# SSD decay matrix: broadcast of the cumulative log-decay through a DRAM scratch tile instead of selection matmuls, with the causal handling moved after the exponential

A Trainium2 kernel in Tile, reviewed for correctness before it was run.

## The reference

~~~python
import jax, jax.numpy as jnp
from jax import lax
import numpy as np
D_MODEL = 1024
BATCH = 1
SEQ = 512
DEPTH = 1
GLA_HEADS = 4
GLA_DK = 128
GLA_DV = 256
GLA_KEY = GLA_HEADS * GLA_DK
GLA_VAL = GLA_HEADS * GLA_DV
GLA_GATE_RANK = 16
GLA_GATE_NORM = 16.0
GLA_CHUNK = 64
SSM_INNER = 2 * D_MODEL
SSM_HEADDIM = 64
SSM_HEADS = SSM_INNER // SSM_HEADDIM
SSM_GROUPS = 4
SSM_HPG = SSM_HEADS // SSM_GROUPS
SSM_STATE = 128
SSM_CONV = 4
SSM_CHUNK = 128
SSM_BC = SSM_GROUPS * SSM_STATE
SSM_XBC = SSM_INNER + 2 * SSM_BC
FFN_HIDDEN = 2816
FFN_CONV = 3
PLE_DIM = 256
EPS = 1e-6
IN_SPLITS = (GLA_KEY, GLA_KEY, GLA_VAL, GLA_VAL, GLA_GATE_RANK,
             SSM_INNER, SSM_XBC, SSM_HEADS, D_MODEL, D_MODEL)
IN_WIDTH = sum(IN_SPLITS)
kernel_name = "hybrid_gla_ssd_gated_merge_block"
def rms_norm(x, gain):
    xf = x.astype(jnp.float32)
    y = xf * lax.rsqrt(jnp.mean(xf * xf, axis=-1, keepdims=True) + EPS)
    return (y * gain.astype(jnp.float32)).astype(x.dtype)
def split_cols(a, sizes):
    idx, s = [], 0
    for n in sizes[:-1]:
        s += n
        idx.append(s)
    return jnp.split(a, idx, axis=-1)
def causal_dwconv(x, w):
    k_width, ch = w.shape
    return lax.conv_general_dilated(
        x, w.astype(x.dtype)[:, None, :], window_strides=(1,),
        padding=[(k_width - 1, 0)], dimension_numbers=('NWC', 'WIO', 'NWC'),
        feature_group_count=ch)
def gla_mixer(q, k, v, g_out, a_lr, w_gate, b_gate, head_norm):
    f32 = jnp.float32
    bsz, seq, _ = q.shape
    H, dk, dv, C = GLA_HEADS, GLA_DK, GLA_DV, GLA_CHUNK
    n = seq // C
    g_log = jax.nn.log_sigmoid((a_lr @ w_gate + b_gate).astype(f32)) / GLA_GATE_NORM
    qf = q.astype(f32).reshape(bsz, n, C, H, dk) * (dk ** -0.5)
    kf = k.astype(f32).reshape(bsz, n, C, H, dk)
    vf = v.astype(f32).reshape(bsz, n, C, H, dv)
    b = jnp.cumsum(g_log.reshape(bsz, n, C, H, dk), axis=2)
    b_last = b[:, :, -1]
    q_t = qf * jnp.exp(b)
    k_t = kf * jnp.exp(-b)
    causal = jnp.tril(jnp.ones((C, C), dtype=bool))
    att = jnp.where(causal, jnp.einsum('bnihd,bnjhd->bnhij', q_t, k_t), 0.0)
    o_intra = jnp.einsum('bnhij,bnjhv->bnihv', att, vf)
    u = jnp.einsum('bnchd,bnchv->nbhdv', kf * jnp.exp(b_last[:, :, None] - b), vf)
    decay = jnp.exp(b_last).transpose(1, 0, 2, 3)
    def step(state, inp):
        dec, u_n = inp
        return dec[..., None] * state + u_n, state
    _, s_prev = lax.scan(step, jnp.zeros((bsz, H, dk, dv), f32), (decay, u))
    o_inter = jnp.einsum('bnihd,nbhdv->bnihv', q_t, s_prev)
    o = (o_intra + o_inter).reshape(bsz, seq, H, dv)
    o = o * lax.rsqrt(jnp.mean(o * o, axis=-1, keepdims=True) + EPS) * head_norm.astype(f32)
    o = o.reshape(bsz, seq, GLA_VAL) * jax.nn.silu(g_out.astype(f32))
    return o.astype(q.dtype)
def ssd_mixer(z, xbc, dt_raw, w_conv, b_conv, dt_bias, a_log, d_skip, out_norm):
    f32 = jnp.float32
    bsz, seq, _ = xbc.shape
    G, J, P, N, L = SSM_GROUPS, SSM_HPG, SSM_HEADDIM, SSM_STATE, SSM_CHUNK
    nc = seq // L
    xbc = jax.nn.silu(causal_dwconv(xbc, w_conv) + b_conv)
    xs, bm, cm = jnp.split(xbc, [SSM_INNER, SSM_INNER + SSM_BC], axis=-1)
    dt = jax.nn.softplus(dt_raw.astype(f32) + dt_bias.astype(f32))
    a_head = -jnp.exp(a_log.astype(f32)).reshape(G, J)
    X = xs.astype(f32).reshape(bsz, nc, L, G, J, P)
    dtc = dt.reshape(bsz, nc, L, G, J)
    Bc = bm.astype(f32).reshape(bsz, nc, L, G, N)
    Cc = cm.astype(f32).reshape(bsz, nc, L, G, N)
    a_cs = jnp.cumsum(dtc * a_head, axis=2)
    Xdt = X * dtc[..., None]
    seg = a_cs[:, :, :, None] - a_cs[:, :, None]
    causal = jnp.tril(jnp.ones((L, L), dtype=bool))[:, :, None, None]
    l_dec = jnp.exp(jnp.where(causal, seg, -jnp.inf))
    scores = jnp.einsum('bclgn,bcsgn->bclsg', Cc, Bc)
    y_diag = jnp.einsum('bclsgj,bcsgjp->bclgjp', scores[..., None] * l_dec, Xdt)
    decay_states = jnp.exp(a_cs[:, :, -1:] - a_cs)
    states = jnp.einsum('bclgn,bclgjp->cbgjpn', Bc, Xdt * decay_states[..., None])
    chunk_decay = jnp.exp(a_cs[:, :, -1]).transpose(1, 0, 2, 3)
    def step(state, inp):
        dec, s_n = inp
        return dec[..., None, None] * state + s_n, state
    _, s_prev = lax.scan(step, jnp.zeros((bsz, G, J, P, N), f32), (chunk_decay, states))
    y_off = jnp.einsum('bclgn,cbgjpn->bclgjp', Cc, s_prev) * jnp.exp(a_cs)[..., None]
    y = y_diag + y_off + X * d_skip.astype(f32).reshape(G, J)[..., None]
    y = y.reshape(bsz, seq, SSM_INNER) * jax.nn.silu(z.astype(f32))
    yg = y.reshape(bsz, seq, G, SSM_INNER // G)
    yg = yg * lax.rsqrt(jnp.mean(yg * yg, axis=-1, keepdims=True) + EPS)
    y = yg.reshape(bsz, seq, SSM_INNER) * out_norm.astype(f32)
    return y.astype(z.dtype)
def setup_inputs(seed: int = 0) -> dict:
    key = jax.random.key(seed)
    ks = jax.random.split(key, 26)
    def nrm(k, shape, scale):
        return jax.random.normal(k, shape, jnp.float32) * scale
    def gain(k, width):
        return 1.0 + nrm(k, (DEPTH, width), 0.02)
    dt0 = jnp.exp(jax.random.uniform(ks[8], (DEPTH, SSM_HEADS), jnp.float32,
                                     np.log(1e-3), np.log(1e-1)))
    return {
        "x": nrm(ks[0], (BATCH, SEQ, D_MODEL), 1.0),
        "p": nrm(ks[1], (DEPTH, BATCH, SEQ, PLE_DIM), 1.0),
        "mixer_norm": gain(ks[2], D_MODEL),
        "w_in": nrm(ks[3], (DEPTH, D_MODEL, IN_WIDTH), D_MODEL ** -0.5),
        "w_gla_gate": nrm(ks[4], (DEPTH, GLA_GATE_RANK, GLA_KEY), GLA_GATE_RANK ** -0.5),
        "b_gla_gate": nrm(ks[5], (DEPTH, GLA_KEY), 0.1),
        "gla_norm": gain(ks[6], GLA_DV),
        "w_ssm_conv": nrm(ks[7], (DEPTH, SSM_CONV, SSM_XBC), SSM_CONV ** -0.5),
        "b_ssm_conv": nrm(ks[9], (DEPTH, SSM_XBC), 0.02),
        "dt_bias": dt0 + jnp.log(-jnp.expm1(-dt0)),
        "a_log": jnp.log(jax.random.uniform(ks[10], (DEPTH, SSM_HEADS), jnp.float32, 1.0, 16.0)),
        "d_skip": 1.0 + nrm(ks[11], (DEPTH, SSM_HEADS), 0.02),
        "ssm_norm": gain(ks[12], SSM_INNER),
        "w_branch_a": nrm(ks[13], (DEPTH, GLA_VAL, D_MODEL), GLA_VAL ** -0.5),
        "w_branch_b": nrm(ks[14], (DEPTH, SSM_INNER, D_MODEL), SSM_INNER ** -0.5),
        "w_out": nrm(ks[15], (DEPTH, D_MODEL, D_MODEL), D_MODEL ** -0.5),
        "ffn_norm": gain(ks[16], D_MODEL),
        "w_ffn_up": nrm(ks[17], (DEPTH, D_MODEL, 2 * FFN_HIDDEN), D_MODEL ** -0.5),
        "w_ffn_conv": nrm(ks[18], (DEPTH, FFN_CONV, FFN_HIDDEN), FFN_CONV ** -0.5),
        "b_ffn_conv": nrm(ks[19], (DEPTH, FFN_HIDDEN), 0.02),
        "w_ffn_down": nrm(ks[20], (DEPTH, FFN_HIDDEN, D_MODEL), FFN_HIDDEN ** -0.5),
        "ple_norm": gain(ks[21], D_MODEL),
        "w_ple_gate": nrm(ks[22], (DEPTH, D_MODEL, D_MODEL), D_MODEL ** -0.5),
        "w_ple_proj": nrm(ks[23], (DEPTH, PLE_DIM, D_MODEL), PLE_DIM ** -0.5),
        "final_norm": 1.0 + nrm(ks[24], (D_MODEL,), 0.02),
    }
def reference(x, p, mixer_norm, w_in, w_gla_gate, b_gla_gate, gla_norm, w_ssm_conv,
              b_ssm_conv, dt_bias, a_log, d_skip, ssm_norm, w_branch_a, w_branch_b,
              w_out, ffn_norm, w_ffn_up, w_ffn_conv, b_ffn_conv, w_ffn_down,
              ple_norm, w_ple_gate, w_ple_proj, final_norm):
    for i in range(DEPTH):
        h = rms_norm(x, mixer_norm[i])
        proj = h @ w_in[i]
        (q, k, v, g_out, a_lr, z, xbc, dt_raw, gate_a, gate_b) = split_cols(proj, IN_SPLITS)
        o_a = gla_mixer(q, k, v, g_out, a_lr, w_gla_gate[i], b_gla_gate[i], gla_norm[i])
        o_b = ssd_mixer(z, xbc, dt_raw, w_ssm_conv[i], b_ssm_conv[i], dt_bias[i],
                        a_log[i], d_skip[i], ssm_norm[i])
        merged = (jax.nn.sigmoid(gate_a) * (o_a @ w_branch_a[i])
                  + jax.nn.sigmoid(gate_b) * (o_b @ w_branch_b[i]))
        x = x + merged @ w_out[i]
        h = rms_norm(x, ffn_norm[i])
        act, lin = jnp.split(h @ w_ffn_up[i], 2, axis=-1)
        act = causal_dwconv(act, w_ffn_conv[i]) + b_ffn_conv[i]
        x = x + (jax.nn.gelu(act) * lin) @ w_ffn_down[i]
        g = jax.nn.sigmoid(rms_norm(x, ple_norm[i]) @ w_ple_gate[i])
        x = x + g * (p[i] @ w_ple_proj[i])
    return rms_norm(x, final_norm)
_first_inputs = setup_inputs
def setup_inputs(seed=0):
    import zlib
    import numpy as np
    out = dict(_first_inputs(seed))
    spreads = {}
    factors = {'mixer_norm': 2.923,
     'b_gla_gate': 4.317,
     'gla_norm': 8.0,
     'b_ssm_conv': 4.062,
     'd_skip': 7.73,
     'ssm_norm': 6.125,
     'ffn_norm': 4.364,
     'b_ffn_conv': 6.443,
     'ple_norm': 8.0,
     'final_norm': 2.852}
    for name, (base, spread) in spreads.items():
        noise = np.random.default_rng([zlib.crc32(name.encode()), seed]).standard_normal(out[name].shape)
        drawn = base * np.exp(spread * noise) if base else spread * noise
        out[name] = __import__('jax').numpy.asarray(drawn.astype(out[name].dtype))
    for name, factor in factors.items():
        out[name] = (out[name] * factor).astype(out[name].dtype)
    return out
_narrow_inputs = setup_inputs
def setup_inputs(seed=0):
    out = dict(_narrow_inputs(seed))
    wider = {'b_ssm_conv': 4.13, 'd_skip': 12.0, 'ssm_norm': 7.29, 'ple_norm': 12.0, 'final_norm': 3.21}
    for name, times in wider.items():
        mean = out[name].mean()
        out[name] = (mean + times * (out[name] - mean)).astype(out[name].dtype)
    return out
_drawn_inputs = setup_inputs
def setup_inputs(seed=0):
    import zlib
    import numpy as np
    out = dict(_drawn_inputs(seed))
    spreads = {}
    factors = {'d_skip': 3.135, 'ple_norm': 6.16}
    for name, (base, spread) in spreads.items():
        noise = np.random.default_rng([zlib.crc32(name.encode()), seed]).standard_normal(out[name].shape)
        drawn = base * np.exp(spread * noise) if base else spread * noise
        out[name] = __import__('jax').numpy.asarray(drawn.astype(out[name].dtype))
    for name, factor in factors.items():
        out[name] = (out[name] * factor).astype(out[name].dtype)
    return out
~~~

## The kernel before

This version passed the check below.

Parts that the change does not touch are left out, as marked.

~~~python
from contextlib import ExitStack
import concourse.bass as bass
import concourse.tile as tile
from concourse import mybir
from concourse.masks import make_identity
from concourse._compat import with_exitstack
F32 = mybir.dt.float32
R = mybir.dt.float32r
AF = mybir.ActivationFunctionType
ALU = mybir.AluOpType
PSUM = bass.MemoryType.PSUM
P = 128
T = 512
NT = 4
D = 1024
KD = 8
EPS = 1e-6
GH = 4
GDV = 256
SG = 4
HPG = 8
FH = 2816
KF = FH // P
OFF_Q, OFF_K, OFF_V, OFF_G, OFF_ALR = 0, 512, 1024, 2048, 3072
OFF_Z = 3088
OFF_X = OFF_Z + 2048
OFF_DT = OFF_X + 3072
OFF_GA = OFF_DT + 32
OFF_GB = OFF_GA + 1024
TCARGS = dict(schedule_with_timeline_sim=True)
# ... lines 31 to 33 left out
def tile_hybrid_block(
    ctx: ExitStack,
    tc: tile.TileContext,
    x,
# ... lines 38 to 54 left out
):
    nc = tc.nc
    V, S, G, TE = nc.vector, nc.scalar, nc.gpsimd, nc.tensor
    cp = ctx.enter_context(tc.tile_pool(name="cp", bufs=1))
    wp = ctx.enter_context(tc.tile_pool(name="wp", bufs=1))
    hp = ctx.enter_context(tc.tile_pool(name="hp", bufs=1))
    rx = ctx.enter_context(ExitStack())
    rp = [rx.enter_context(tc.tile_pool(name="rp", bufs=1)), 2]
    pmm = ctx.enter_context(tc.tile_pool(name="pmm", bufs=1, space=PSUM))
    psm = ctx.enter_context(tc.tile_pool(name="psm", bufs=1, space=PSUM))
    def mm_ps(name):
        return pmm.tile([P, T], F32, tag="mm", name=name, bufs=4)
    def sm_ps(name):
        return psm.tile([P, T], F32, tag="sm", name=name, bufs=4)
    ident = cp.tile([P, P], F32, name="ident")
    make_identity(nc, ident)
    neghalf = cp.tile([P, 4], F32, name="neghalf")
    G.memset(neghalf, -0.5)
    cmask = cp.tile([P, P], F32, name="cmask")
    G.memset(cmask, 1.0)
    G.affine_select(
        out=cmask, in_=cmask, pattern=[[1, P]], compare_op=ALU.is_ge, fill=0.0,
        base=0, channel_multiplier=-1,
    )
    gmask = cp.tile([P, P], F32, name="gmask")
    G.memset(gmask, 1.0)
    G.affine_select(
        out=gmask, in_=gmask, pattern=[[1, P]], compare_op=ALU.is_ge, fill=0.0,
        base=0, channel_multiplier=-1,
    )
    G.memset(gmask[:64, 64:], 0.0)
    sel64 = cp.tile([64, 32], R, name="sel64")
    V.tensor_copy(sel64[0:32, :], ident[0:32, 0:32])
    V.tensor_copy(sel64[32:64, :], ident[32:64, 32:64])
    prm = cp.tile([P, 232], F32, name="prm")
    dsk = cp.tile([P, 32], F32, name="dsk")
    def load_params():
        nc.sync.dma_start(prm, params)
        nc.sync.dma_start(dsk, d_skip.to_broadcast([P, 32]))
    cw = prm[:, 0:96].rearrange("p (n k) -> p n k", k=4)
    cb = prm[:, 96:120]
    ssn = prm[:, 120:136]
    bga = prm[:, 136:140]
    gln = prm[:, 140:142]
    fw = prm[:, 142:208].rearrange("p (n k) -> p n k", k=3)
    fb = prm[:, 208:230]
    dtb = prm[:32, 230:231]
    alog = prm[:32, 231:232]
    def gain_bc(pool, name, src):
        t = pool.tile([P, D], F32, tag="gain", name=name, bufs=1)
        nc.sync.dma_start(t, src.to_broadcast([P, D]))
        return t
    nuid = [0]
# ... lines 108 to 118 left out
    def wload(parts, kt, ncols):
        raw = rp[0].tile([P, kt, ncols], F32, tag="raw", name=f"raw{uid()}", bufs=rp[1])
        c = 0
        for src in parts:
            n = src.shape[1]
            nc.sync.dma_start(
                raw[:, :, c : c + n], src.rearrange("(k p) n -> p k n", p=P)
            )
            c += n
        return raw
    def wsplit(raw, a, b, bufs=4, eng=V):
        u = uid()
        hi = wp.tile([P, a, b], R, tag="whi", name=f"whi{u}", bufs=bufs)
        lo = wp.tile([P, a, b], R, tag="wlo", name=f"wlo{u}", bufs=bufs)
        S.copy(hi, raw)
        eng.tensor_tensor(lo, raw, f32(hi), op=ALU.subtract)
        return hi, lo
    def mm3(ps, lh, ll, rh, rl, first, last):
# ... lines 137 to 139 left out
    def proj_a(srcs, act, nk, emit, halves=False, raws=None):
# ... lines 141 to 163 left out
        while i < len(srcs):
            n = min(len(srcs) - i, 1024 // (nk * P) * 2)
            with ahead():
                raw = wload(srcs[i : i + n], nk, n * P)
# ... lines 168 to 185 left out
            i += n
    def proj_b(src, act, nk, emit, tail=False, split_last=False):
        pss = [mm_ps(f"pb{uid()}") for _ in range(NT)]
        ws = []
        for k0 in range(0, nk, 4):
            n = min(4, nk - k0)
            with ahead():
                raw = wload([src[k0 * P : (k0 + n) * P, :]], n, 512)
                for k1 in range(0, n, 2):
                    ws.append(wsplit(raw[:, k1 : k1 + 2, :], 2, 512))
        nw = len(ws)
        nt = min(nw, 4) if tail else 0
        order = [(i, t) for i in range(nw - nt) for t in range(NT)]
        order += [(i, t) for t in range(NT) for i in range(nw - nt, nw)]
# ... lines 200 to 214 left out
        if split_last:
# ... lines 216 to 218 left out
            for q in range(2):
                ps = pss[t][:, :256] if q == 0 else mm_ps(f"pb{uid()}")[:, :256]
                c = slice(256 * q, 256 * q + 256)
                for k in range(nk):
# ... lines 223 to 229 left out
    STEPS = (
# ... lines 231 to 238 left out
    def combine(pool, g2, ch, cl, j):
        t = pool.tile([P, 4, 256], F32, tag="cmb", name=f"cmb{uid()}", bufs=1)
        a1, a21, a22 = g2[:, :, :256], g2[:, 0, 256:], g2[:, 1, 256:]
        V.tensor_tensor(t[:, 0, :], a22, a21, op=ALU.subtract)
        V.tensor_tensor(t[:, 3, :], t[:, 0, :], a1[:, 0, :], op=ALU.add)
        V.tensor_tensor(t[:, 1, :], a1[:, 0, :], a21, op=ALU.subtract)
        V.tensor_tensor(t[:, 2, :], t[:, 3, :], a1[:, 1, :], op=ALU.subtract)
        for c, src in ((slice(0, 2), a1), (2, a22), (3, t[:, 0, :]), (slice(5, 7), t[:, 1:3, :])):
            S.copy(ch[:, c, j, :], src)
            V.tensor_tensor(cl[:, c, j, :], src, f32(ch[:, c, j, :]), op=ALU.subtract)
        S.activation(ch[:, 4, j, :], t[:, 3, :], AF.Copy, scale=-1.0)
        V.scalar_tensor_tensor(
            out=cl[:, 4, j, :], in0=t[:, 3, :], scalar=-1.0, in1=f32(ch[:, 4, j, :]),
            op0=ALU.mult, op1=ALU.subtract,
        )
    def weights(r, v, parts, kh):
        n = len(parts)
        if n < 3:
            raw = r[parts] = rp[0].tile([P, kh, 512], F32, tag="raw", name=f"raw{uid()}", bufs=rp[1])
            for i, q in enumerate(parts):
                blk = v[int(q[0]) - 1][:, :, 512 * int(q[1]) - 512 : 512 * int(q[1])]
                if i == 0:
                    nc.sync.dma_start(raw, blk)
                else:
                    nc.gpsimd.dma_start(raw, blk, accum_op=ALU.add)
# ... lines 264 to 267 left out
        for k in range(0, kh, 2):
            q = slice(k, min(k + 2, kh))
            G.tensor_tensor(raw[:, q, :], raw[:, q, :], r[more,][:, q, :], op=ALU.add)
        return raw
    def strassen(src, ch, cl, kh, add):
        v = src.rearrange("(k two p) n -> two p k n", two=2, p=P)
        banks, r = {}, {}
        for n, (c, parts, b, th, h, sign) in enumerate(STEPS):
            with ahead():
                raw = r[parts] if parts in r else weights(r, v, parts, kh)
                ws = [wsplit(raw[:, k : min(k + 2, kh), :], min(2, kh - k), 512) for k in range(0, kh, 2)]
            new = b not in banks
            if new:
                banks[b] = [sm_ps(f"s{b}{uid()}") for _ in range(2)]
            for t in range(2):
                ps = banks[b][t]
                tok = slice(t * P, (t + 1) * P)
                for k in range(kh):
                    hi, lo = ws[k // 2]
                    a_h, a_l = ch[:, c, k, tok], cl[:, c, k, tok]
                    TE.matmul(ps, lhsT=a_h, rhs=hi[:, k % 2, :], start=new and k == 0, stop=False, skip_group_check=True)
                    TE.matmul(ps, lhsT=a_h, rhs=lo[:, k % 2, :], start=False, stop=False, skip_group_check=True)
                    TE.matmul(ps, lhsT=a_l, rhs=hi[:, k % 2, :], start=False, stop=k == kh - 1, skip_group_check=True)
                with ahead(50000):
                    add(2 * th + t, h, ps, sign, n)
# ... lines 293 to 296 left out
    class Norm:
        def __init__(self, pool, xt, name, tag="xn", bufs=2):
            self.x = [xt[:, :512], xt[:, 512:]]
            self.name = name
            xn = pool.tile([P, 2, 512], F32, tag=tag, name=name, bufs=bufs)
            self.xn = [xn[:, h, :] for h in range(2)]
            self.ss = cp.tile([P, 4], F32, tag="ss", name=name + "s", bufs=4)
            self.rs = cp.tile([P, 1], F32, tag="rs", name=name + "r", bufs=4)
            self.n = 0
        def square(self, h, a=0, b=512, eng=None):
# ... lines 307 to 311 left out
            else:
                S.activation(self.xn[h][:, a:b], self.x[h][:, a:b], AF.Square, scale=D**-0.5, accum_out=self.ss[:, self.n : self.n + 1])
            self.n += 1
        def gather(self):
# ... lines 316 to 331 left out
        def scaled_gained(self, h, eng):
            if eng is V:
                V.tensor_scalar(out=self.xn[h], in0=self.xn[h], scalar1=self.rs, scalar2=None, op0=ALU.mult)
            else:
                S.activation(self.xn[h], self.xn[h], AF.Copy, scale=self.rs)
            return self.xn[h]
    def transpose_split(xn, dst, t, h, name):
        dh, dl = dst
        tok = slice(t * P, (t + 1) * P)
        ps = sm_ps(f"{name}{h}")
        for k in range(4):
            TE.transpose(ps[:, k * P : (k + 1) * P], xn[:, k * P : (k + 1) * P], ident)
        pv = ps.rearrange("p (k t) -> p k t", k=4)
        S.copy(dh[:, 4 * h : 4 * h + 4, tok], pv)
        V.tensor_tensor(
            dl[:, 4 * h : 4 * h + 4, tok], pv, f32(dh[:, 4 * h : 4 * h + 4, tok]), op=ALU.subtract
        )
    def norm_T(nm, gain, dst, t):
# ... lines 350 to 352 left out
    def new_hT(name):
        return (
            hp.tile([P, KD, T], R, tag="hTh", name=name + "h"),
            hp.tile([P, KD, T], R, tag="hTl", name=name + "l"),
# ... lines 357 to 360 left out
    with tc.tile_pool(name="xin", bufs=1, reuse_waits="tile") as xin:
        with ahead(200000):
            xts = [xin.tile([P, D], F32, name=f"xt{t}") for t in range(NT)]
            raw0 = [rp[0].tile([P, KD, 2 * P], F32, tag="raw", name=f"raw0_{i}", bufs=rp[1]) for i in range(2)]
            def load_x(t):
                nc.sync.dma_start(xts[t], x[t * P : (t + 1) * P, :])
            def load_w(i):
                nc.sync.dma_start(
                    raw0[i // 2][:, :, i % 2 * P : (i % 2 + 1) * P], srcs0[i].rearrange("(k p) n -> p k n", p=P)
                )
# ... lines 371 to 398 left out
                    transpose_split(nms[t].scaled_gained(h, V), hT, t, h, nms[t].name + "T")
            ws0.append(w0(3))
    load_params()
    mx = ctx.enter_context(ExitStack())
    ap_ = mx.enter_context(tc.tile_pool(name="accp", bufs=1, reuse_waits="tile"))
    accb = ap_.tile([P, KD, T], F32, name="accb")
    dx = ExitStack()
    dts = dx.enter_context(tc.tile_pool(name="dts", bufs=1, side="right"))
    alr = dts.tile([48, T], F32, name="alr")
    wgt = dts.tile([48, 512], F32, name="wgt")
    nc.sync.dma_start(wgt[32:48, :], w_gla_gate)
    qt = dts.tile([P, NT, P], F32, name="qt")
    ncsT = dts.tile([P, T], R, name="ncsT")
    cdb = dts.tile([P, NT, 32], F32, name="cdb")
    sx = ExitStack()
    sp = sx.enter_context(tc.tile_pool(name="sp", bufs=1, reuse_waits="tile"))
    sel = sp.tile([P, 2, HPG, P], R, name="sel")
    if True:
        pick = sp.tile([P, 2, P], F32, tag="S", name="pick", bufs=2)
        G.memset(pick, 0.0)
        for v in range(2):
            G.affine_select(
                out=pick[:, v, :], in_=pick[:, v, :], pattern=[[1, P]], compare_op=ALU.not_equal, fill=1.0,
                base=64 - 64 * v, channel_multiplier=-1,
            )
        G.memset(pick[64:65, 0, :64], 0.0)
        G.memset(pick[64:65, 0, 64:], 1.0)
        G.memset(pick[64:65, 1, :], 0.0)
        G.tensor_copy(sel[64:], pick[64:].unsqueeze(2).to_broadcast([64, 2, HPG, P]))
    def heads(ap, c0, g):
        return qt[:, c0, ap + 8 * g : ap + 8 * g + 8].unsqueeze(2).to_broadcast([P, 8, 64])
    def h8(ap):
        return ap.rearrange("p (j d) -> p j d", j=8)
    st = {}
    def ssd_tiles(g):
        Xg = sp.tile([P, NT, 512], F32, tag="Xg", name=f"Xg{g}", bufs=2)
        BT = sp.tile([P, T], F32, tag="BT", name=f"BT{g}", bufs=2)
        CT = sp.tile([P, T], F32, tag="CT", name=f"CT{g}", bufs=2)
        st.setdefault(g, {}).update(X=Xg, BT=BT, CT=CT)
    def ssd_proj(g, lo, hi, halves=False, raws=None):
        Xg, BT, CT = st[g]["X"], st[g]["BT"], st[g]["CT"]
        tiles = [16 + g, 20 + g] + [4 * g + i for i in range(4)]
        def emit(i, ps):
            i += lo
            ct = tiles[i]
            acc = sp.tile([P, T], F32, tag="acc", name=f"acc{ct}", bufs=2)
            S.activation(acc, ps, AF.Identity, scale=cw[:, ct, 3:4], bias=cb[:, ct : ct + 1])
            for s in (1, 2, 3):
                V.scalar_tensor_tensor(
# ... lines 448 to 454 left out
            else:
                S.activation(acc, acc, AF.Silu)
                pt = sm_ps(f"xt_{ct}")
                for c in range(NT):
                    TE.transpose(pt[:, c * P : (c + 1) * P], acc[:, c * P : (c + 1) * P], ident)
                S.copy(Xg[:, :, (i - 2) * P : (i - 1) * P], pt.rearrange("p (c d) -> p c d", c=NT))
        proj_a(
            [w_in[:, OFF_X + ct * P : OFF_X + (ct + 1) * P] for ct in tiles[lo:hi]], hT, KD, emit, halves, raws,
        )
    def ssd_z(g):
        sz = [sp.tile([P, 512], F32, tag="sz", name=f"sz{g}_{t}", bufs=4) for t in range(NT)]
# ... lines 466 to 470 left out
    def ssd_pre(g):
        Xg, BT, CT = st[g]["X"], st[g]["BT"], st[g]["CT"]
        ps = sm_ps(f"bt{g}")
        for c in range(NT):
            TE.transpose(ps[:, c * P : (c + 1) * P], BT[:, c * P : (c + 1) * P], ident)
        Bt = sp.tile([P, NT, P], F32, tag="Bt", name=f"Btok{g}", bufs=1)
        S.copy(Bt, ps.rearrange("p (c n) -> p c n", c=NT))
        ps = sm_ps(f"sc{g}")
        for c in range(NT):
            cc = slice(c * P, (c + 1) * P)
            TE.matmul(ps[:, cc], lhsT=BT[:, cc], rhs=CT[:, cc], start=True, stop=True)
        sc = sp.tile([P, NT, P], F32, tag="sc", name=f"scm{g}", bufs=1)
        V.tensor_tensor(
            sc, ps.rearrange("p (c l) -> p c l", c=NT), cmask.unsqueeze(1).to_broadcast([P, NT, P]), op=ALU.mult
        )
        G.tensor_copy(
            sel[:64], sel64[:, 8 * g : 8 * g + 8].unsqueeze(1).unsqueeze(3).to_broadcast([64, 2, HPG, P])
        )
        Ls = [sp.tile([P, HPG, P], F32, tag="L", name=f"L{g}_{c}", bufs=4) for c in range(NT)]
        for j in range(HPG):
            h = 8 * g + j
            pb = sm_ps(f"bc{h}").rearrange("p (c v l) -> p c v l", c=NT, v=2)
            nv = ncsT.rearrange("p (c v l) -> p c v l", c=NT, v=2)
            for v in range(2):
                TE.matmul(pb[:, :, v, :], lhsT=sel[:, v, j, :], rhs=nv[:, :, v, :], start=True, stop=True)
            for c in range(NT):
                S.activation(
                    Ls[c][:, j, :].rearrange("p (v l) -> p v l", v=2), pb[:, c], AF.Exp, scale=-1.0,
                    bias=qt[:, c, 32 + h : 33 + h],
                )
        st[g].update(Bt=Bt, Ls=Ls, sc=sc)
    def ssd_core(g):
        Xg, CT, Bt, Ls, sc = (st[g][k] for k in ("X", "CT", "Bt", "Ls", "sc"))
        state = None
        if True:
            for c in range(NT):
                L = Ls[c]
                cc = slice(c * P, (c + 1) * P)
                V.tensor_tensor(L, L, sc[:, c : c + 1, :].to_broadcast([P, HPG, P]), op=ALU.mult)
                xdt = sp.tile([P, 512], F32, tag="xdt", name=f"xdt{g}_{c}", bufs=2)
                V.tensor_tensor(h8(xdt), h8(Xg[:, c, :]), heads(0, c, g), op=ALU.mult)
                po = None
                if c > 0:
                    po = sm_ps(f"yo{g}_{c}")
                    TE.matmul(po, lhsT=CT[:, cc], rhs=state, start=True, stop=True)
                py = sm_ps(f"yd{g}_{c}")
                for j in range(HPG):
                    TE.matmul(
                        py[:, j * 64 : (j + 1) * 64], lhsT=L[:, j, :], rhs=xdt[:, j * 64 : (j + 1) * 64],
                        start=True, stop=True,
                    )
                if c < NT - 1:
                    xdc = sp.tile([P, 512], F32, tag="xdc", name=f"xdc{g}_{c}", bufs=2)
                    G.tensor_tensor(h8(xdc), h8(Xg[:, c, :]), heads(96, c, g), op=ALU.mult)
                    pst = sm_ps(f"st{g}_{c}")
                    TE.matmul(pst, lhsT=Bt[:, c, :], rhs=xdc, start=True, stop=True)
                    ns = sp.tile([P, 512], F32, tag="S", name=f"S{g}_{c}", bufs=2)
                    if c == 0:
                        S.copy(ns, pst)
                    else:
                        G.tensor_tensor(
                            h8(ns), h8(state),
                            cdb[:, c, 8 * g : 8 * g + 8].unsqueeze(2).to_broadcast([P, 8, 64]), op=ALU.mult,
                        )
                        V.tensor_tensor(ns, ns, pst, op=ALU.add)
                G.tensor_tensor(
                    h8(Xg[:, c, :]), h8(Xg[:, c, :]),
                    dsk[:, 8 * g : 8 * g + 8].unsqueeze(2).to_broadcast([P, 8, 64]), op=ALU.mult,
                )
                V.tensor_tensor(Xg[:, c, :], Xg[:, c, :], py, op=ALU.add)
                if c > 0:
                    yt = sp.tile([P, 512], F32, tag="yt", name=f"yt{g}_{c}", bufs=2)
# ... lines 543 to 546 left out
    def ssd_gate(g):
        Xg, sz = st[g]["X"], st[g]["sz"]
        ss = cp.tile([P, 4], F32, tag="ss4", name=f"yss{g}", bufs=2)
        rs = cp.tile([P, 4], F32, tag="rs4", name=f"yrs{g}", bufs=2)
# ... lines 551 to 556 left out
        obh = sp.tile([P, 4, T], R, tag="obh", name=f"obh{g}", bufs=1)
        obl = sp.tile([P, 4, T], R, tag="obl", name=f"obl{g}", bufs=1)
        for k in range(4):
            ps = sm_ps(f"ot{g}_{k}")
            for c in range(NT):
                TE.transpose(ps[:, c * P : (c + 1) * P], Xg[:, c, k * P : (k + 1) * P], ident)
            gcol = ssn[:, 4 * g + k : 4 * g + k + 1]
            S.activation(obh[:, k, :], ps, AF.Copy, scale=gcol)
            V.scalar_tensor_tensor(
                out=obl[:, k, :], in0=ps, scalar=gcol, in1=f32(obh[:, k, :]), op0=ALU.mult, op1=ALU.subtract
            )
        st[g]["ob"] = (obh, obl)
    def ssd_branch(g):
        def emit(n, ps):
            if g == 0:
                S.copy(accb[:, n, :], ps)
            else:
                V.tensor_tensor(accb[:, n, :], accb[:, n, :], ps, op=ALU.add)
# ... lines 575 to 578 left out
    ssd_tiles(0)
    ssd_proj(0, 0, 4, True, ws0)
    if True:
        raw = wload([w_in[:, OFF_DT : OFF_DT + 32], w_in[:, OFF_ALR : OFF_ALR + 16]], KD, 48)
        dhi, dlo = wsplit(raw, KD, 48)
        ps = mm_ps("psdt")
        for k in range(KD):
            mm3(ps[:48, :], dhi[:, k, :], dlo[:, k, :], hT[0][:, k, :], hT[1][:, k, :], k == 0, k == KD - 1)
        S.copy(alr[32:48, :], ps[32:48, :])
        go = ahead(60000)
        go.__enter__()
        def tl(tag, name, rows=32):
            return sp.tile([rows, T], F32, tag=tag, name=name, bufs=2)
        xr, ab = tl("xdt", "dt_x"), tl("xdt", "dt_ab")
        s1, s2 = tl("xdc", "dt_s1"), tl("xdc", "dt_s2")
        qq, Q = tl("yt", "dt_q"), tl("yt", "dt_Q", P)
        smask = tl("S", "smask")
        G.memset(smask, 1.0)
        G.memset(smask.rearrange("p (c l) -> p c l", c=NT)[:, :, 0:1], 0.0)
        far = sp.tile([P, 64], F32, tag="S", name="far", bufs=2)
        G.memset(far, 2.0**100)
        G.affine_select(
            out=far, in_=far, pattern=[[-1, 64]], compare_op=ALU.is_ge, fill=0.0, base=-65, channel_multiplier=1,
        )
        G.memset(far[64:65, :], 2.0**100)
        G.tensor_copy(
            ncsT[64:, :].rearrange("p (c l) -> p c l", l=64), far[64:, :].unsqueeze(1).to_broadcast([64, 8, 64])
        )
        ae = cp.tile([32, 1], F32, name="ae")
        S.activation(ae, alog, AF.Exp)
        V.tensor_scalar(out=xr, in0=ps[:32, :], scalar1=dtb, scalar2=None, op0=ALU.add)
        V.scalar_tensor_tensor(out=ab, in0=xr, scalar=-1.0, in1=xr, op0=ALU.mult, op1=ALU.max)
        S.activation(ab, ab, AF.Exp, scale=-1.0)
        V.tensor_scalar(out=s1, in0=ab, scalar1=2.0, scalar2=None, op0=ALU.add)
        V.reciprocal(s1, s1)
        V.tensor_tensor(s1, ab, s1, op=ALU.mult)
        V.tensor_tensor(s2, s1, s1, op=ALU.mult)
        V.tensor_scalar(out=qq, in0=s2, scalar1=1.0 / 15.0, scalar2=None, op0=ALU.mult)
        for k in range(6, 0, -1):
            V.scalar_tensor_tensor(
                out=qq, in0=qq, scalar=1.0 / (2 * k + 1), in1=s2, op0=ALU.add, op1=ALU.mult
            )
        V.scalar_tensor_tensor(out=qq, in0=qq, scalar=1.0, in1=s1, op0=ALU.add, op1=ALU.mult)
        V.tensor_scalar(out=xr, in0=xr, scalar1=0.0, scalar2=None, op0=ALU.max)
        V.scalar_tensor_tensor(out=xr, in0=qq, scalar=2.0, in1=xr, op0=ALU.mult, op1=ALU.add)
        S.copy(Q[0:32, :], xr)
        V.tensor_scalar(out=s1, in0=xr, scalar1=ae, scalar2=None, op0=ALU.mult)
        V.tensor_tensor_scan(out=s2, data0=smask, data1=s1, initial=0.0, op0=ALU.mult, op1=ALU.add)
        S.copy(Q[32:64, :], s2)
        S.copy(ncsT[0:32, :], s2)
        V.tensor_tensor(ab, s2, f32(ncsT[0:32, :]), op=ALU.subtract)
        S.copy(ncsT[32:64, :], ab)
        S.activation(Q[64:96, :], s2, AF.Exp, scale=-1.0)
        s2v = s2.rearrange("p (c l) -> p c l", c=NT)
        V.tensor_tensor(
            s1.rearrange("p (c l) -> p c l", c=NT), s2v, s2v[:, :, P - 1 : P].to_broadcast([32, NT, P]),
            op=ALU.subtract,
        )
        S.activation(s1, s1, AF.Exp)
        V.tensor_tensor(qq, s1, xr, op=ALU.mult)
        S.copy(Q[96:128, :], qq)
        ps = sm_ps("psq")
        for c in range(NT):
            TE.transpose(ps[:, c * P : (c + 1) * P], Q[:, c * P : (c + 1) * P], ident)
        V.tensor_copy(qt, ps.rearrange("p (c q) -> p c q", c=NT))
        ps = sm_ps("pscd")
        TE.matmul(
            ps[:, : NT * 32], lhsT=ident[:, P - 1 : P].to_broadcast([P, P]), rhs=qt[:, :, 64:96],
            start=True, stop=True,
        )
        V.tensor_copy(cdb, ps[:, : NT * 32].rearrange("p (c h) -> p c h", c=NT))
# ... lines 650 to 652 left out
    for g in range(SG):
# ... lines 654 to 661 left out
        if g + 1 < SG:
            ssd_pre(g + 1)
            ssd_proj(g + 1, 4, 6)
    base = tc.cur_priority
    tc.cur_priority = base + 1200
    ssd_branch(SG - 1)
    tc.cur_priority = base
    sx.close()
    gx = ExitStack()
    oap = gx.enter_context(tc.tile_pool(name="oap", bufs=1, reuse_waits="tile"))
    oah = oap.tile([P, KD, T], R, name="oah")
    oal = oap.tile([P, KD, T], R, name="oal")
    bcp = gx.enter_context(tc.tile_pool(name="bcp", bufs=1, reuse_waits="tile"))
    ggx = ExitStack()
    gp = ggx.enter_context(tc.tile_pool(name="gp", bufs=1, reuse_waits="tile"))
    gsm = gp.tile([P, T], F32, name="gsm")
    G.memset(gsm, 1.0)
    G.memset(gsm.rearrange("p (c l) -> p c l", c=8)[:, :, 0:1], 0.0)
    bcum = [bcp.tile([P, T], F32, tag="bc", name=f"bcum{h}", bufs=4) for h in range(GH)]
    v0 = gp.tile([P, NT, 512], F32, tag="v", name="v0", bufs=2)
    gtmp = []
    for h in range(GH):
        ps = sm_ps(f"gg{h}")
        TE.matmul(ps, lhsT=wgt[32:48, h * P : (h + 1) * P], rhs=alr[32:48, :], start=True, stop=True)
        bc = bcum[h]
        e = gp.tile([P, T], F32, tag=f"E{1 + h // 2}", name=f"ge{h}", bufs=2)
        bcol = bga[:, h : h + 1]
        V.tensor_scalar(out=e, in0=ps, scalar1=bcol, scalar2=None, op0=ALU.add)
        V.tensor_scalar(out=bc, in0=e, scalar1=0.0, scalar2=None, op0=ALU.min)
        V.scalar_tensor_tensor(out=e, in0=e, scalar=-1.0, in1=e, op0=ALU.mult, op1=ALU.max)
        S.activation(e, e, AF.Exp, scale=-1.0)
        gtmp.append(e)
    for h in range(GH):
        bc, e = bcum[h], gtmp[h]
        S.activation(e, e, AF.Ln, bias=1.0)
        V.tensor_tensor(e, bc, e, op=ALU.subtract)
        V.tensor_tensor_scan(out=bc, data0=gsm, data1=e, initial=0.0, op0=ALU.mult, op1=ALU.add)
    def c64(ap):
        return ap.rearrange("p (c l) -> p c l", c=8)
    def ev(ap, o):
        return ap.rearrange("p (c two l) -> p c two l", c=4, two=2)[:, :, o, :]
    def gla_pair_proj(hp2):
        qk = [None] * 4
        ex = []
        for hh in range(2):
            h = 2 * hp2 + hh
            bc = bcum[h]
            E1 = gp.tile([P, T], F32, tag="E1", name=f"E1_{h}", bufs=2)
            E2 = gp.tile([P, T], F32, tag="E2", name=f"E2_{h}", bufs=2)
            E3 = gp.tile([P, T], F32, tag="E3", name=f"E3_{h}", bufs=2)
            S.activation(E1, bc, AF.Exp, scale=1.0 / 16.0)
            S.activation(E2, bc, AF.Exp, scale=-1.0 / 16.0)
            V.tensor_tensor(c64(E3), c64(bc)[:, :, 63:64].to_broadcast([P, 8, 64]), c64(bc), op=ALU.subtract)
            S.activation(E3, E3, AF.Exp, scale=1.0 / 16.0)
            ex.append((E1, E2, E3))
        def emit(i, ps):
# ... lines 718 to 728 left out
        for hh in range(2):
            h = 2 * hp2 + hh
            dc = gp.tile([P, 8], F32, tag="dc", name=f"dc{h}", bufs=2)
            V.tensor_copy(dc, c64(ex[hh][0])[:, :, 63])
            d2 = gp.tile([P, 4], F32, tag="d2", name=f"d2{h}", bufs=2)
# ... lines 734 to 736 left out
        v = v0 if hp2 == 0 else gp.tile([P, NT, 512], F32, tag="v", name=f"v{hp2}", bufs=2)
        sg = gp.tile([P, NT, 512], F32, tag="sg", name=f"sg{hp2}", bufs=1)
        proj_b(
            w_in[:, OFF_V + 512 * hp2 : OFF_V + 512 * (hp2 + 1)], hT, KD,
            lambda t, ps: S.copy(v[:, t, :], ps),
        )
        c0 = hp2 * 256
# ... lines 744 to 752 left out
    def gla_core(h, ex, dec, v, sg):
# ... lines 754 to 756 left out
        vc = slice(hh * 256, hh * 256 + 256)
        ps = sm_ps(f"att{h}")
        pc = sm_ps(f"atc{h}")
        for pp in range(4):
            cc = slice(pp * P, (pp + 1) * P)
            TE.matmul(ps[:, cc], lhsT=ktl[:, cc], rhs=qtl[:, cc], start=True, stop=True)
            TE.matmul(
                pc[:64, pp * 64 : (pp + 1) * 64], lhsT=kpr[:, pp * P : pp * P + 64],
                rhs=qtl[:, pp * P + 64 : (pp + 1) * P], start=True, stop=True,
            )
        att = gp.tile([P, 4, P], F32, tag="att", name=f"attT{h}", bufs=1)
        V.tensor_tensor(
            att, ps.rearrange("p (c l) -> p c l", c=4), gmask.unsqueeze(1).to_broadcast([P, 4, P]), op=ALU.mult
        )
        S.copy(att[:64, :, 64:], pc[:64, :256].rearrange("p (c l) -> p c l", c=4))
        qi = gp.tile([P, T], F32, tag="qi", name=f"qi{h}", bufs=1)
        S.copy(ev(qi, 0), ev(qtl, 0))
        V.tensor_tensor(ev(qi, 1), ev(qtl, 1), dv[:, :, 0:1].to_broadcast([P, 4, 64]), op=ALU.mult)
        ks = gp.tile([P, T], F32, tag="ks", name=f"ks{h}", bufs=1)
        S.copy(ev(ks, 1), ev(kpr, 1))
        V.tensor_tensor(ev(ks, 0), ev(kpr, 0), dv[:, :, 1:2].to_broadcast([P, 4, 64]), op=ALU.mult)
        ps = sm_ps(f"kst{h}")
        for pp in range(4):
            cc = slice(pp * P, (pp + 1) * P)
            TE.transpose(ps[:, cc], ks[:, cc], ident)
        kt_ = gp.tile([P, 4, P], F32, tag="kst", name=f"kstok{h}", bufs=1)
        S.copy(kt_, ps.rearrange("p (c d) -> p c d", c=4))
        on = gp.tile([P, 4, 256], F32, tag="on", name=f"on{h}", bufs=1)
        state = None
        for p2 in range(2):
            po = sm_ps(f"o{h}_{p2}")
            ss = cp.tile([P, 2], F32, tag="ss2", name=f"oss{h}_{p2}", bufs=2)
            rs = cp.tile([P, 2], F32, tag="rs2", name=f"ors{h}_{p2}", bufs=2)
            for pi in range(2):
                pp = 2 * p2 + pi
                o = po[:, pi * 256 : (pi + 1) * 256]
                TE.matmul(o, lhsT=att[:, pp, :], rhs=v[:, pp, vc], start=True, stop=pp == 0)
                if pp > 0:
                    TE.matmul(o, lhsT=qi[:, pp * P : (pp + 1) * P], rhs=state, start=False, stop=True)
                if pp < 3:
                    pu = sm_ps(f"u{h}_{pp}")
                    TE.matmul(pu[:, :256], lhsT=kt_[:, pp, :], rhs=v[:, pp, vc], start=True, stop=True)
                    ns = gp.tile([P, 256], F32, tag="gS", name=f"gS{h}_{pp}", bufs=2)
                    if pp == 0:
                        S.copy(ns, pu[:, :256])
                    else:
                        V.scalar_tensor_tensor(
# ... lines 804 to 815 left out
        for f in range(2):
            ps = sm_ps(f"oaT{h}_{f}")
            for pp in range(4):
                TE.transpose(ps[:, pp * P : (pp + 1) * P], on[:, pp, f * P : (f + 1) * P], ident)
            k = 2 * h + f
            S.activation(oah[:, k, :], ps, AF.Copy, scale=gln[:, f : f + 1])
            V.scalar_tensor_tensor(
                out=oal[:, k, :], in0=ps, scalar=gln[:, f : f + 1], in1=f32(oah[:, k, :]),
                op0=ALU.mult, op1=ALU.subtract,
            )
    a0 = gla_pair_proj(0)
# ... lines 827 to 833 left out
    mtp = gx.enter_context(tc.tile_pool(name="mtp", bufs=1, reuse_waits="tile"))
    mth = mtp.tile([P, KD, T], R, name="mth")
    mtl = mtp.tile([P, KD, T], R, name="mtl")
    gates = {}
    def gate_pair(n0):
        def emit(i, ps):
            n, ab = n0 + i % 2, i // 2
            pool, tag = (mtp, "sg") if n0 % 4 else (bcp, "bc")
            s = pool.tile([P, T], F32, tag=tag, name=f"sgt{ab}_{n}", bufs=4)
            S.activation(s, ps, AF.Sigmoid)
            if ab == 1:
                G.tensor_tensor(s, s, accb[:, n, :], op=ALU.mult)
            gates[ab, n] = s
        proj_a(
            [w_in[:, o + (n0 + i) * P : o + (n0 + i + 1) * P] for o in (OFF_GA, OFF_GB) for i in range(2)],
            hT, KD, emit,
        )
    def branch_pair(n0):
        def emit(i, ps):
# ... lines 853 to 855 left out
            V.tensor_tensor(s, s, gates[1, n], op=ALU.add)
            S.copy(mth[:, n, :], s)
            V.tensor_tensor(mtl[:, n, :], s, f32(mth[:, n, :]), op=ALU.subtract)
        proj_a([w_branch_a[:, (n0 + i) * P : (n0 + i + 1) * P] for i in range(2)], (oah, oal), KD, emit)
    gate_pair(0)
# ... lines 861 to 867 left out
    x2p = ctx.enter_context(tc.tile_pool(name="x2p", bufs=1, side="right", reuse_waits="tile"))
    x2 = [x2p.tile([P, D], F32, name=f"x2_{t}") for t in range(NT)]
    for t in range(NT):
        nc.scalar.dma_start(x2[t], x[t * P : (t + 1) * P, :])
    lnp = ctx.enter_context(tc.tile_pool(name="lnp", bufs=1, side="right", reuse_waits="tile"))
    xnp = gx.enter_context(tc.tile_pool(name="xnp", bufs=1, side="right", reuse_waits="tile"))
# ... lines 874 to 895 left out
    rp[:] = fx.enter_context(tc.tile_pool(name="rp2", bufs=1, reuse_waits="tile")), 5
    fax = ExitStack()
    cmp = fax.enter_context(tc.tile_pool(name="cmp", bufs=1, reuse_waits="tile"))
    ch = cmp.tile([P, 7, 4, 256], R, name="ch")
    cl = cmp.tile([P, 7, 4, 256], R, name="cl")
# ... lines 901 to 903 left out
    def up_emit_for(n0):
        def emit(i, ps):
            n = n0 + i % 2
            if i == 0:
                acts[n0] = cmp.tile([P, 2, T], F32, tag="g2", name=f"g2_{n0}", bufs=5)
            acc = acts[n0][:, i % 2, :]
            if i < 2:
                S.activation(acc, ps, AF.Identity, scale=fw[:, n, 2:3], bias=fb[:, n : n + 1])
                for s in (1, 2):
                    V.scalar_tensor_tensor(
# ... lines 914 to 969 left out
    pt = rp[0].tile([P, NT, 256], F32, tag="raw", name="pt", bufs=rp[1])
    nc.sync.dma_start(pt, p.rearrange("(t q) d -> q t d", q=P))
    pTh, pTl = (cmp.tile([P, 2, T], R, tag="g2", name=f"pT{c}", bufs=5) for c in "hl")
# ... lines 973 to 983 left out
    pjs = [rp[0].tile([P, 4, 512], F32, tag="raw", name=f"pj{i}", bufs=rp[1]) for i in range(2)]
# ... lines 985 to 989 left out
    gtp = fx.enter_context(tc.tile_pool(name="gtp", bufs=1, reuse_waits="tile"))
    def piece(name, dt=F32):
        return gtp.tile([P, T], dt, tag="g", name=name, bufs=24)
# ... lines 993 to 1052 left out
def kernel(**inputs):
# ... lines 1054 to 1058 left out
    for name, a in _layout(inputs).items():
        arrays[f"in_{name}_dram"] = a
        args.append(
            nc.dram_tensor(f"in_{name}_dram", a.shape, mybir.dt.from_np(a.dtype), kind="ExternalInput").ap()
        )
    args.append(nc.dram_tensor("out_0_dram", (T, D), F32, kind="ExternalOutput").ap())
# ... lines 1065 to 1069 left out
~~~

## The change

The SSD branch needs, per head and chunk, the matrix exp(s2[s] − s2[l]) with source positions on partitions. Instead of broadcasting the cumulative row with selector matmuls on TensorE and evacuating from PSUM, the code writes the row once to a DRAM tile and reads it back with a partition-broadcast DMA straight into the `L` tiles. The exponential then runs in place, and a fused min-with-1 and multiply by the masked scores takes care of the non-causal half. This frees TensorE time, PSUM slots and the selector constants in SBUF.

~~~diff
--- before.py
+++ after.py
@@ -82,11 +82,8 @@
         out=gmask, in_=gmask, pattern=[[1, P]], compare_op=ALU.is_ge, fill=0.0,
         base=0, channel_multiplier=-1,
     )
     G.memset(gmask[:64, 64:], 0.0)
-    sel64 = cp.tile([64, 32], R, name="sel64")
-    V.tensor_copy(sel64[0:32, :], ident[0:32, 0:32])
-    V.tensor_copy(sel64[32:64, :], ident[32:64, 32:64])
     prm = cp.tile([P, 232], F32, name="prm")
     dsk = cp.tile([P, 32], F32, name="dsk")
     def load_params():
         nc.sync.dma_start(prm, params)
@@ -407,25 +404,13 @@
     alr = dts.tile([48, T], F32, name="alr")
     wgt = dts.tile([48, 512], F32, name="wgt")
     nc.sync.dma_start(wgt[32:48, :], w_gla_gate)
     qt = dts.tile([P, NT, P], F32, name="qt")
-    ncsT = dts.tile([P, T], R, name="ncsT")
+    dram = ctx.enter_context(tc.tile_pool(name="dram", bufs=1, space=bass.MemoryType.DRAM))
+    ncsd = dram.tile([NT, 32, P], F32, name="ncsd")
     cdb = dts.tile([P, NT, 32], F32, name="cdb")
     sx = ExitStack()
     sp = sx.enter_context(tc.tile_pool(name="sp", bufs=1, reuse_waits="tile"))
-    sel = sp.tile([P, 2, HPG, P], R, name="sel")
-    if True:
-        pick = sp.tile([P, 2, P], F32, tag="S", name="pick", bufs=2)
-        G.memset(pick, 0.0)
-        for v in range(2):
-            G.affine_select(
-                out=pick[:, v, :], in_=pick[:, v, :], pattern=[[1, P]], compare_op=ALU.not_equal, fill=1.0,
-                base=64 - 64 * v, channel_multiplier=-1,
-            )
-        G.memset(pick[64:65, 0, :64], 0.0)
-        G.memset(pick[64:65, 0, 64:], 1.0)
-        G.memset(pick[64:65, 1, :], 0.0)
-        G.tensor_copy(sel[64:], pick[64:].unsqueeze(2).to_broadcast([64, 2, HPG, P]))
     def heads(ap, c0, g):
         return qt[:, c0, ap + 8 * g : ap + 8 * g + 8].unsqueeze(2).to_broadcast([P, 8, 64])
     def h8(ap):
         return ap.rearrange("p (j d) -> p j d", j=8)
@@ -482,22 +467,16 @@
         sc = sp.tile([P, NT, P], F32, tag="sc", name=f"scm{g}", bufs=1)
         V.tensor_tensor(
             sc, ps.rearrange("p (c l) -> p c l", c=NT), cmask.unsqueeze(1).to_broadcast([P, NT, P]), op=ALU.mult
         )
-        G.tensor_copy(
-            sel[:64], sel64[:, 8 * g : 8 * g + 8].unsqueeze(1).unsqueeze(3).to_broadcast([64, 2, HPG, P])
-        )
         Ls = [sp.tile([P, HPG, P], F32, tag="L", name=f"L{g}_{c}", bufs=4) for c in range(NT)]
-        for j in range(HPG):
-            h = 8 * g + j
-            pb = sm_ps(f"bc{h}").rearrange("p (c v l) -> p c v l", c=NT, v=2)
-            nv = ncsT.rearrange("p (c v l) -> p c v l", c=NT, v=2)
-            for v in range(2):
-                TE.matmul(pb[:, :, v, :], lhsT=sel[:, v, j, :], rhs=nv[:, :, v, :], start=True, stop=True)
-            for c in range(NT):
+        for c in range(NT):
+            src = ncsd[c : c + 1, 8 * g : 8 * g + 8, :].rearrange("c h l -> c (h l)").to_broadcast([P, HPG * P])
+            nc.sync.dma_start(Ls[c].rearrange("p h l -> p (h l)"), src)
+            for j in range(HPG):
+                h = 8 * g + j
                 S.activation(
-                    Ls[c][:, j, :].rearrange("p (v l) -> p v l", v=2), pb[:, c], AF.Exp, scale=-1.0,
-                    bias=qt[:, c, 32 + h : 33 + h],
+                    Ls[c][:, j, :], Ls[c][:, j, :], AF.Exp, scale=-1.0, bias=qt[:, c, 32 + h : 33 + h],
                 )
         st[g].update(Bt=Bt, Ls=Ls, sc=sc)
     def ssd_core(g):
         Xg, CT, Bt, Ls, sc = (st[g][k] for k in ("X", "CT", "Bt", "Ls", "sc"))
@@ -505,9 +484,12 @@
         if True:
             for c in range(NT):
                 L = Ls[c]
                 cc = slice(c * P, (c + 1) * P)
-                V.tensor_tensor(L, L, sc[:, c : c + 1, :].to_broadcast([P, HPG, P]), op=ALU.mult)
+                V.scalar_tensor_tensor(
+                    out=L, in0=L, scalar=1.0, in1=sc[:, c : c + 1, :].to_broadcast([P, HPG, P]),
+                    op0=ALU.min, op1=ALU.mult,
+                )
                 xdt = sp.tile([P, 512], F32, tag="xdt", name=f"xdt{g}_{c}", bufs=2)
                 V.tensor_tensor(h8(xdt), h8(Xg[:, c, :]), heads(0, c, g), op=ALU.mult)
                 po = None
                 if c > 0:
@@ -594,17 +576,8 @@
         qq, Q = tl("yt", "dt_q"), tl("yt", "dt_Q", P)
         smask = tl("S", "smask")
         G.memset(smask, 1.0)
         G.memset(smask.rearrange("p (c l) -> p c l", c=NT)[:, :, 0:1], 0.0)
-        far = sp.tile([P, 64], F32, tag="S", name="far", bufs=2)
-        G.memset(far, 2.0**100)
-        G.affine_select(
-            out=far, in_=far, pattern=[[-1, 64]], compare_op=ALU.is_ge, fill=0.0, base=-65, channel_multiplier=1,
-        )
-        G.memset(far[64:65, :], 2.0**100)
-        G.tensor_copy(
-            ncsT[64:, :].rearrange("p (c l) -> p c l", l=64), far[64:, :].unsqueeze(1).to_broadcast([64, 8, 64])
-        )
         ae = cp.tile([32, 1], F32, name="ae")
         S.activation(ae, alog, AF.Exp)
         V.tensor_scalar(out=xr, in0=ps[:32, :], scalar1=dtb, scalar2=None, op0=ALU.add)
         V.scalar_tensor_tensor(out=ab, in0=xr, scalar=-1.0, in1=xr, op0=ALU.mult, op1=ALU.max)
@@ -624,11 +597,10 @@
         S.copy(Q[0:32, :], xr)
         V.tensor_scalar(out=s1, in0=xr, scalar1=ae, scalar2=None, op0=ALU.mult)
         V.tensor_tensor_scan(out=s2, data0=smask, data1=s1, initial=0.0, op0=ALU.mult, op1=ALU.add)
         S.copy(Q[32:64, :], s2)
-        S.copy(ncsT[0:32, :], s2)
-        V.tensor_tensor(ab, s2, f32(ncsT[0:32, :]), op=ALU.subtract)
-        S.copy(ncsT[32:64, :], ab)
+        for c in range(NT):
+            nc.scalar.dma_start(ncsd[c], s2[:, c * P : (c + 1) * P])
         S.activation(Q[64:96, :], s2, AF.Exp, scale=-1.0)
         s2v = s2.rearrange("p (c l) -> p c l", c=NT)
         V.tensor_tensor(
             s1.rearrange("p (c l) -> p c l", c=NT), s2v, s2v[:, :, P - 1 : P].to_broadcast([32, NT, P]),
~~~

## The check

The check is the build for the chip, then a run in the instruction-level simulator with its race detector on. The run must end, and the outputs must be finite and agree with the reference within bounds. The ways it can end:

A. it passes
B. a data race: two accesses to the same memory (SBUF, PSUM or DRAM) that nothing orders, a PSUM bank conflict among them
C. a semaphore race: a wait that different increments can meet, or an increment or clear that is not ordered with a wait and can change what the wait sees
D. deadlock or hang: instructions wait on each other for ever, whether the build finds the cycle, the simulator stops, or the run times out
E. NaN or inf turns up in an output or on the way
F. wrong values: finite, but they differ from the reference by more than the check allows
G. a read of memory that was never written or still holds another tile's data, or an access out of bounds
H. the build refuses the kernel: no space, an operand or instruction that the hardware rules do not allow, or a check of the builder such as low-precision accumulation
I. the chip stops the program with an error

## The review, before the run

**DRAM ordering.** `ncsd` is written by four `nc.scalar.dma_start(ncsd[c], s2[:, c * P : (c + 1) * P])` and read by the sync queue in `ssd_pre`. It is a tile from a DRAM pool, so the framework tracks the read after write and puts the completion wait on the reader. The two queues alone would not order them. `ncsd` is written once, so there is no later WAR. Safe.

**s2 reuse.** `s2` sits in tag `xdc` with two slots, and real `xdc` tiles reuse it later. The DMA reads count as accesses before its release. After the DMAs `s2` is only read. Safe.

**Shapes.** `ncsd[c]` is [32, 128], as is the `s2` slice. `ncsd[c : c + 1, 8 * g : 8 * g + 8, :]` merges to a contiguous [1, 1024] and is broadcast over partitions, the same form as `d_skip.to_broadcast`. The destination is a [128, 1024] view of `Ls[c]`. Every byte is written before the activations read it.

**Slots.** Tag `L` has four slots and each group takes four, as before. Only the first writer changes, from ScalarE to a DMA. Group g+1 waits on reads by `ssd_core(g)`, which needs nothing from g+1. PSUM tag `sm` loses users and gains none. Tag `S` loses `pick` and `far`. SBUF use falls. No cycle found.

**Pools.** The DRAM pool is entered in `ctx` between SBUF pools. PSUM pools already overlap SBUF pools that appear to close out of order, so spaces seem independent.

**Causal half: the place that deserves least trust.** Before, rows 64 and up of `ncsT` held 2^100 patterns that `sel` added to every position with l < s. The exponent there was about −2^100 and Exp gave 0. The new code exponentiates those positions unmasked: `S.activation(Ls[c][:, j, :], Ls[c][:, j, :], AF.Exp, scale=-1.0, bias=qt[:, c, 32 + h : 33 + h])` computes exp(s2[s] − s2[l]). `s2` is a running sum of positive terms dt·a, so for l < s the argument is positive.

Its size follows from the inputs. The normalised row is scaled by about 2.923, so `dt_raw` has a standard deviation of about 2.9. For a middling head, dt0 = 0.01 gives a bias near −4.6, and the mean softplus is about 0.14. With a near 8.5, each step adds about 1.2, and 127 steps add about 150. A head with dt0 near 0.1 and a near 16 has a mean dt near 0.54 and reaches about 1100. Fp32 exp overflows above 88.7. Many heads therefore write +inf in the corner where s is large and l small.

The later `op0=ALU.min` with scalar 1.0 turns +inf into 1, and `sc`, already multiplied by `cmask`, is 0 there. The product is a clean 0, with no 0·inf. On the causal side L ≤ 1, so the clamp changes nothing. If infinities in flight are tolerated, the result is right. The clamp is needed only because inf occurs: a large finite value would already vanish against the zero mask.

The infinity still stands in SBUF as the output of one instruction and the input of the next. A simulator that demands finite values of each instruction stops at the first such Exp in `ssd_pre(0)`. The old path never produced one. A safe form clamps the exponent to at most 0 before Exp, or restores the additive mask.

**Numerics otherwise.** Bias and row both come from fp32 `s2`. The hi/lo float32r split is gone, so the difference is at least as accurate. In-place Exp and a stride-0 middle dimension in `in1` are forms already used in this kernel. `ALU.min` is also in use already.

**Leftover names.** `sel64`, `sel`, `ncsT`, `pick` and `far` have no remaining use in the code shown.

Chances: A 36%, B 3%, C 1%, D 2%, E 49%, F 3%, G 2%, H 4%, I 0%.

Forecast: E.

## The result

The version produced NaN or inf.

~~~text
NonfiniteError: dt.float32@L0_0_579_set+256:[[1024, 128], [1, 128]]_acted has 4808 nonfinite elements, 29.345703125%
~~~

## The repair

A later version passed the same check. Against the failing version:

~~~diff
--- before.py
+++ after.py
@@ -466,35 +466,34 @@
             TE.matmul(ps[:, cc], lhsT=BT[:, cc], rhs=CT[:, cc], start=True, stop=True)
         sc = sp.tile([P, NT, P], F32, tag="sc", name=f"scm{g}", bufs=1)
         V.tensor_tensor(
             sc, ps.rearrange("p (c l) -> p c l", c=NT), cmask.unsqueeze(1).to_broadcast([P, NT, P]), op=ALU.mult
         )
         Ls = [sp.tile([P, HPG, P], F32, tag="L", name=f"L{g}_{c}", bufs=4) for c in range(NT)]
         for c in range(NT):
             src = ncsd[c : c + 1, 8 * g : 8 * g + 8, :].rearrange("c h l -> c (h l)").to_broadcast([P, HPG * P])
             nc.sync.dma_start(Ls[c].rearrange("p h l -> p (h l)"), src)
+            own = qt[:, c, 32 + 8 * g : 40 + 8 * g].unsqueeze(2).to_broadcast([P, HPG, P])
+            V.tensor_tensor(Ls[c], Ls[c], own, op=ALU.max)
             for j in range(HPG):
                 h = 8 * g + j
                 S.activation(
                     Ls[c][:, j, :], Ls[c][:, j, :], AF.Exp, scale=-1.0, bias=qt[:, c, 32 + h : 33 + h],
                 )
         st[g].update(Bt=Bt, Ls=Ls, sc=sc)
     def ssd_core(g):
         Xg, CT, Bt, Ls, sc = (st[g][k] for k in ("X", "CT", "Bt", "Ls", "sc"))
         state = None
         if True:
             for c in range(NT):
                 L = Ls[c]
                 cc = slice(c * P, (c + 1) * P)
-                V.scalar_tensor_tensor(
-                    out=L, in0=L, scalar=1.0, in1=sc[:, c : c + 1, :].to_broadcast([P, HPG, P]),
-                    op0=ALU.min, op1=ALU.mult,
-                )
+                V.tensor_tensor(L, L, sc[:, c : c + 1, :].to_broadcast([P, HPG, P]), op=ALU.mult)
                 xdt = sp.tile([P, 512], F32, tag="xdt", name=f"xdt{g}_{c}", bufs=2)
                 V.tensor_tensor(h8(xdt), h8(Xg[:, c, :]), heads(0, c, g), op=ALU.mult)
                 po = None
                 if c > 0:
                     po = sm_ps(f"yo{g}_{c}")
                     TE.matmul(po, lhsT=CT[:, cc], rhs=state, start=True, stop=True)
                 py = sm_ps(f"yd{g}_{c}")
                 for j in range(HPG):
                     TE.matmul(
~~~

## Which parts matter

Each of these was run through the same check:

- only the part of the repair at lines 475 to 475 (from `for j in range(HPG):`) of the failing version: passed the check
- only the part of the repair at lines 488 to 491 (from `V.scalar_tensor_tensor(`) of the failing version: produced NaN or inf, as before

## Why

**The fault.** The Exp in `ssd_pre` now runs on positions outside the causal half, with large positive arguments:

`Ls[c][:, j, :], Ls[c][:, j, :], AF.Exp, scale=-1.0, bias=qt[:, c, 32 + h : 33 + h],`

The input is the broadcast row s2[l]. The bias is s2[s] for partition s, from `S.copy(Q[32:64, :], s2)` and the transpose into `qt`. The result is exp(s2[s] − s2[l]).

`s2` is a scan, restarted per chunk, of `s1`, which is `xr` times `ae`. `xr` is a softplus and `ae` is an exponential, so neither is negative and `s2` never falls within a chunk. For l ≥ s the argument is at most 0. For l < s it is positive and grows with the distance s − l. Fp32 overflows once it passes about 88.7.

The old path covered this corner before the exponential. `far` put 2^100 entries into `ncsT[64:, :]`, and the selector matmuls added them at l < s. The argument there was hugely negative and Exp gave 0. The change deleted that and left the corner to two later steps: the `op0=ALU.min` with scalar 1.0, and the zeros that `cmask` had put into `sc`. Both act on `L` after the infinity has been written.

**The message.** `L0_0` is the tile of g = 0 and c = 0. The row step 1024 is `HPG * P` elements, so `+256` counts elements, and 256 = 2 × 128 gives j = 2. The slice has 128 × 128 = 16384 elements, and 4808 / 16384 is the printed 29.345703125%.

The corner l < s holds 128 × 127 / 2 = 8128 elements, so about 59% of it overflowed. If s2 rose evenly, 4808 elements would mean overflow from a distance of about 31 steps, a rise of about 2.9 per step. That is an estimate, but it agrees with inputs where `a_log` reaches ln 16 and the norm gain is near 2.9. The suffix `_acted` points to the activation's own result, before the clamp in `ssd_core`.

**The repair.** Two new lines precede the Exp. `own` is s2[s] broadcast along l, and `V.tensor_tensor(Ls[c], Ls[c], own, op=ALU.max)` replaces s2[l] by max(s2[l], s2[s]). The argument becomes at most 0 everywhere. In the causal half s2[l] ≥ s2[s], so the maximum changes nothing. In the other half the argument is 0, Exp gives 1, and `sc` multiplies it by 0.

The part runs decide. The max alone, with the old min still in `ssd_core`, passed. Removing the min alone failed as before. The max is therefore the cure, and replacing `scalar_tensor_tensor` by a plain multiply is tidying that the max makes possible. Without the max, that plain multiply would compute inf × 0; that step was not seen, because the check stops at the Exp.

The max removes the overflow at its source, so it does not merely hide it from the check.

**Not settled.** Whether the failing version would have reached correct outputs had the check let the infinities pass was not run. By the arithmetic, min(inf, 1) = 1 and 1 × 0 = 0, so the values might have been right. The DMA round trip through `ncsd` is unchanged in the repaired version, which passed, so it played no part.

## On a chip

Probably only the checker objects: a +inf from Exp would be clamped to 1 by the `ALU.min` and then multiplied by a masked 0, which rests on the code's arithmetic and was not run on a chip. The Trainium skill's "ScalarE: Activation LUTs" gives exp's result for an infinite input as infinite, but does not state what a large finite argument returns, so the exact value in that corner is not shown.

## The review in hindsight

The review named the cause and chose the right letter. The deciding step was to ask what the new Exp sees at l < s now that the 2^100 rows are gone, and then to size it: "Fp32 exp overflows above 88.7. Many heads therefore write +inf in the corner where s is large and l small." It placed the stop at "the first such Exp in `ssd_pre(0)`", and the message names a tile of g = 0.

Its remark that "The clamp is needed only because inf occurs" was a useful reading of the code: a min with 1 ahead of a zero mask suggests that infinities were to be expected. Its proposed form, "clamps the exponent to at most 0 before Exp", is what the repair's max does.

It left 36% on a pass; its text leaves open whether infinities in flight are tolerated. That the masked product would be "a clean 0" remains unproved by any run.

## What to carry to other kernels

When a mask moves from before an exponential to after it, work out the argument in the masked half with the real input scales; anything above about 88.7 overflows fp32 there. A clamp or zero mask afterwards does not help in a check that inspects the activation's own result. Bound the argument before the exponential, as the max against the row's own cumulative value did here.
